# A change to a kernel

A Trainium2 kernel in raw Bass. Each change is traced through the code before it is run; then its result is given, and at the end why.

## The inputs

From the reference program:

~~~python
D_MODEL = 1024
BATCH = 1
SEQ = 256
DEPTH = 2
N_MIXERS = 2
N_CONV_LAYERS = (DEPTH + 1) // 2
N_ATTN_LAYERS = DEPTH // 2
D_FF = 2816
CONV_WIDTH = 3
HEAD_DIM = 64
N_HEADS = D_MODEL // HEAD_DIM
DILATION_GROUPS = ((128, 1), (512, 4), (2048, 16))
N_GROUPS = len(DILATION_GROUPS)
BLOCK = 128
N_BUCKETS = 32
MAX_EXACT = N_BUCKETS // 2
MAX_DISTANCE = 2048
RMS_EPS = 1e-6
NEG_INF = -1e30
DEPTH_2 = 1
RET_HEADS = 4
RET_DK = 128
RET_DV = D_MODEL // RET_HEADS
GDN_HEADS = 4
GDN_DK = 128
GDN_DV = D_MODEL // GDN_HEADS
CHUNK = 64
CONV_K = 4
N_GROUPS_2 = 4
EXPERTS_PER_GROUP = 4
TOP_K = 2
D_FF_EXPERT = 512
ROPE_BASE = 10000.0
NORM_EPS = 1e-6
L2_EPS = 1e-6
N_MOD = 6
RET_QK = RET_HEADS * RET_DK
RET_V = RET_HEADS * RET_DV
GDN_QK = GDN_HEADS * GDN_DK
GDN_V = GDN_HEADS * GDN_DV
IN_WIDTHS = (RET_QK, RET_QK, RET_V, RET_V, GDN_QK, GDN_QK, GDN_V, GDN_V, GDN_HEADS, GDN_HEADS, D_MODEL, D_MODEL)
D_IN = sum(IN_WIDTHS)
F32 = jnp.float32
_drawn_inputs = setup_inputs
def setup_inputs(seed=0):
    out = dict(first_inputs(seed))
    for name, value in second_inputs(seed + 1).items():
        if name != "x":
            out[name + "_2"] = value
    return out
def setup_inputs(seed=0):
    import zlib
    import numpy as np
    out = dict(_drawn_inputs(seed))
    spreads = {}
    factors = {'attn_q_gain': 7.848,
     'attn_k_gain': 7.566,
     'mod_b_2': 4.138,
     'norm_mix_w_2': 8.0,
     'gdn_a_log_2': 4.455,
     'gdn_dt_bias_2': 3.543,
     'gdn_norm_w_2': 8.0,
     'norm_ffn_w_2': 8.0,
     'b_group_2': 8.0,
     'b_router_2': 33.427}
    for name, (base, spread) in spreads.items():
        noise = np.random.default_rng([zlib.crc32(name.encode()), seed]).standard_normal(out[name].shape)
        drawn = base * np.exp(spread * noise) if base else spread * noise
        out[name] = jnp.asarray(drawn.astype(out[name].dtype))
    for name, factor in factors.items():
        out[name] = (out[name] * factor).astype(out[name].dtype)
    return out
~~~

## The kernel

This version passes the check below. Parts that the changes do not touch are left out, as marked.

~~~python
from contextlib import ExitStack
import numpy as np
import concourse.bass as bass
from concourse import mybir
F32 = mybir.dt.float32
F32R = mybir.dt.float32r
ALU = mybir.AluOpType
ACT = mybir.ActivationFunctionType
AX_X = mybir.AxisListType.X
P = 128
T = 256
TT = T // P
D = 1024
# ... lines 14 to 20 left out
HEADS, DH = 16, 64
ATT_G = 3
DILATION = ((128, 1), (512, 4), (2048, 16))
BUCKETS = 32
RH, DK, DV = 4, 128, 256
# ... lines 26 to 52 left out
RQ, RK, RV, RG, GQKV, GZ, GA, GATE_A, GATE_B = 0, 512, 1024, 2048, 3072, 5120, 6144, 6152, 7176
D_IN = 8200
CHUNKS = (("rq", RQ), ("rk", RK), ("rv0", RV), ("rv1", RV + 512),
# ... lines 56 to 59 left out
LEVELS = 7
DIST = 384
def build(nc, a, out):
    with ExitStack() as ctx:
        sems = {}
# ... lines 65 to 79 stand in the diff
            done = 0
            for name, n in steps:
                AT[name], COUNTER[name] = done, counter
                done += n
        def S(name):
            name = COUNTER.get(name, name)
            if name not in sems:
                sems[name] = ctx.enter_context(nc.semaphore(name))
            return sems[name]
# ... lines 89 to 100 left out
        ident = sb("ident", [P, P])
        ones = sb("ones", [P, P])
        eps = sb("eps", [P, 1])
        root = sb("root", [P, 1])
# ... lines 105 to 110 left out
        ps = ctx.enter_context(nc.psum_tensor("ps", [P, 8, 512], F32))
# ... lines 112 to 165 left out
        with ExitStack() as sc:
            gr = sb("gr", [P, TT, D], F32, sc)
            gg = sb("gg", [P, TT, D], F32, sc)
            gqk = sb("gqk", [P, TT, 2, RH, DK], F32, sc)
            gv = sb("gv", [P, TT, RH, DV], F32, sc)
# ... lines 171 to 174 left out
            gnw = sb("gnw", [P, DV], F32, sc)
            sm = sb("sm", [P, 40, 8], F32, sc)
            wab = sb("wab", [P, KT, 8], F32, sc)
            gab = sb("gab", [8, T], F32, sc)
            sig = sb("sig", [P, TT, 512], F32, sc)
# ... lines 180 to 193 left out
            with ExitStack() as s2:
                ldB = sb("ldB", [P, TT, RH, P], F32, s2)
                dec = sb("dec", [P, TT, RH, P], F32, s2)
                amat = sb("amat", [P, TT, RH, P], F32, s2)
                amatT = sb("amatT", [P, TT, RH, P], F32, s2)
                inv = sb("inv", [P, TT, RH, P], F32, s2)
                invT = sb("invT", [P, TT, RH, P], F32, s2)
                ybuf = ldB
                lvl = [sb("lvl", [P, TT, RH, P], F32, s2), amat]
                gT = sb("gT", [P, 2, RH, T], F32, s2)
                qgT = sb("qgT", [P, RH, P], F32, s2)
                wT = sb("wT", [P, RH, P], F32, s2)
        gv_flat = gv[:, :, :, :].rearrange("p t h d -> p t (h d)")
        u_sb = w16[:, 0:2048].rearrange("p (t h d) -> p t h d", t=TT, h=RH)
        s_sb = w16[:, 2048:3072].rearrange("p (h d) -> p h d", h=RH)
        vnew = w16[:, 3072:4096].rearrange("p (h d) -> p h d", h=RH)
# ... lines 210 to 266 left out
        def out_unit(pe, u, o_hi, o_lo, k0, first, last, it=None, per=0):
# ... lines 268 to 271 left out
            for k, t in order:
                for n in range(2):
                    ts, ns = slice(t * P, t * P + P), slice(n * 512, n * 512 + 512)
# ... lines 275 to 279 left out
        def tok_unit(pe, u, half, banks, turn=None):
# ... lines 281 to 283 left out
            for k in range(4):
                kk = 4 * half + k
                wait_pair(pe, turn, kk)
                for t in range(TT):
                    ts = slice(t * P, t * P + P)
# ... lines 289 to 291 left out
        def feat_unit(pe, u, bank, turn=None):
# ... lines 293 to 332 left out
        def turn_act(act, n, scale, shift):
            for k in range(KT):
# ... lines 335 to 338 left out
                else:
                    ins = nc.scalar.activation(val[:, k, :], src, ACT.Identity, scale=scale[:, k:k + 1],
                                               bias=0.0 if shift is None else shift[:, k:k + 1])
# ... lines 342 to 368 left out
        def ffn_sp(sp, f, w_in, w_out, mod_src=None, mod_ring=None, mod_n=0):
# ... lines 370 to 394 left out
            def step(i, it):
# ... lines 396 to 409 left out
        def ffn_act(act, f):
            m = f.mem
            def step(i, it):
# ... lines 413 to 436 left out
        def ffn_dve(dve, f, mod_ring=None, mod_part=None, mod_acc=None, mod_n=0):
# ... lines 438 to 454 left out
            def step(i, it):
# ... lines 456 to 489 left out
        def ffn_pe(pe, f, turn=None):
            m = f.mem
            def step(i, it):
# ... lines 493 to 529 left out
        def add_to_h(dve, last_unit, factor):
            for t in range(TT):
                wait_acc(dve, last_unit, t)
                for n in range(2):
                    hs = h[:, t, n * 512:n * 512 + 512]
# ... lines 535 to 603 left out
        CB = [(0, 1, 2), (3, 4, 5), (6, 7, 0), (1, 2, 3)]
# ... lines 605 to 638 left out
        def conv_dve(dve):
            nc.vector.memset(vpad[:, :, 0:2], 0.0).then_inc(S("conv_pad"), 1)
            dve.wait_ge(S("conv_pad"), 1)
            def mix(i):
                wait_used(dve, U0["conv"] + 3 * i + 2)
                dve.wait_ge(S("conv_c"), i + 1)
                bank = ps[:, CB[i][2], :].rearrange("p (f t) -> p f t", f=2)
# ... lines 646 to 659 left out
                bank = ps[:, CB[i][0], :].rearrange("p (f t) -> p f t", f=2)
# ... lines 661 to 689 left out
        BIAS_PARTS = 12
        def bias_pool(pool):
# ... lines 692 to 695 left out
            step = ATT_G * HEADS // BIAS_PARTS
# ... lines 697 to 716 left out
        def att_pe(pe, n):
# ... lines 718 to 756 left out
            def values(s):
# ... lines 758 to 762 left out
                for g in range(ATT_G):
                    for b in range(nb):
                        c = g * nb + b
                        last = nc.tensor.matmul(ps[:, O[t], (hd % 8) * DH:(hd % 8) * DH + DH], probT[t][:, c * P:c * P + P],
                                                vt[:, g, b, hd * DH:hd * DH + DH], start=(c == 0), stop=(c == ATT_G * nb - 1),
                                                skip_group_check=True)
# ... lines 769 to 783 left out
        def att_act(act, n):
# ... lines 785 to 807 left out
            def exp(s):
# ... lines 809 to 811 left out
                nc.scalar.activation(x, x, ACT.Exp, bias=namax[:, s % 4:s % 4 + 1],
                                     accum_out=asum[:, t, hd:hd + 1]).then_inc(S("att_exp"), 1)
# ... lines 814 to 826 left out
        def att_dve(dve, n):
# ... lines 828 to 860 left out
            def logits(s):
# ... lines 862 to 868 left out
                nc.vector.tensor_tensor_reduce(prob[t][hd % 2][:, :].rearrange("p (g w) -> p g w", g=ATT_G),
                                               src.rearrange("p (g w) -> p g w", g=ATT_G), bt[hd % 2][:, :, T - w:T],
                                               1.0, -3.0e38, ALU.add, ALU.max, amax[:, s % 4:s % 4 + 1]).then_inc(S("att_logit"), 1)
                dve.wait_ge(S("att_logit"), s + 1)
                nc.vector.tensor_scalar(namax[:, s % 4:s % 4 + 1], amax[:, s % 4:s % 4 + 1], -1.0, None, ALU.mult).then_inc(S("att_nmax"), 1)
            def half_out(hf):
                dve.wait_ge(S("att_value"), 16 * (hf + 1))
                hs = slice(8 * hf, 8 * hf + 8)
                nc.vector.reciprocal(arec[:, :, hs], asum[:, :, hs]).then_inc(S("att_rec"), 1)
# ... lines 878 to 903 left out
        def row(i, n=8):
            return sm[:, i, 0:n]
        def th(i):
            return sm[:, i, :].rearrange("p (t h) -> p t h", t=TT)
        def spread(x, n):
            k = x.shape[-1]
            return x.rearrange("p (k o) -> p k o", o=1).to_broadcast([P, k, n])
# ... lines 911 to 921 left out
        def mix_pool(pool):
# ... lines 923 to 934 left out
            for lv in range(1, LEVELS):
                for t in range(TT):
                    if lv == 1:
                        pool.wait_ge(S("gd_at_copy"), AT["gd_at_copy"] + 2)
                        pool.wait_ge(S("gd_inv0"), AT["gd_inv0"] + 4)
                    if lv >= 3:
                        pool.wait_ge(S("gd_y"), 2 * (lv - 3) + t + 1)
                    nc.gpsimd.tensor_tensor(lvl[lv % 2][:, t, :, :], amatT[:, t, :, :],
                                            levT[:, lv:lv + 1, :].to_broadcast([P, RH, P]), ALU.mult).then_inc(S("gd_lvl"), 1)
# ... lines 944 to 946 left out
        def mix_proj_pe(pe, n):
# ... lines 948 to 956 left out
            for c in range(len(CHUNKS)):
                if c == 2:
                    pe.wait_ge(S("gab_sb"), 1)
                    for t in range(TT):
                        last = nc.tensor.transpose(ps[:, 5, t * 8:t * 8 + 8], gab[:, t * P:t * P + P], ident[0:8, 0:8])
                    last.then_inc(S("gab_mm"), 1)
                if c >= 2:
                    pe.wait_ge(S("proj_copy"), 2 * (c - 1))
# ... lines 965 to 969 left out
                    ret_turn_pe(pe)
                if c == 6:
                    ret_scores_pe(pe)
                if c == 7:
# ... lines 974 to 979 stand in the diff
                wait_used(act, U0["mix"] + m)
                if m >= 2:
                    act.wait_ge(S("gc_conv"), m - 1)
                else:
                    act.wait_ge(S("gd_pad"), 2)
                nc.scalar.activation(xpad[m % 2][:, :, GDN_TAPS - 1:T + GDN_TAPS - 1],
                                     ps[:, m % CB2, :].rearrange("p (f t) -> p f t", f=2), ACT.Copy).then_inc(S("gc_copy"), 1)
# ... lines 987 to 989 left out
            for m in range(8):
# ... lines 991 to 995 left out
                if m == 5:
                    const_wait(act)
                    nc.scalar.activation(wab_hi[:, :, :], wab[:, :, :], ACT.Copy).then_inc(S("wab_hi"), 1)
            def post(c):
                kind = CHUNKS[c][0]
                half = int(kind[2]) if len(kind) == 3 else 0
                hs = slice(half * 512, half * 512 + 512)
                wait_used(act, U0["mix"] + 8 + 2 * c + 1)
                if kind[:2] in ("ga", "gb") and kind not in ("ga0",):
                    act.wait_ge(S("sig_used"), {"ga1": 1, "gb0": 2, "gb1": 3}[kind])
                for t in range(TT):
# ... lines 1007 to 1009 left out
                    nc.scalar.activation(dst, ps[:, 2 * (c % 2) + t, :], func).then_inc(S("proj_copy"), 1)
            for c in range(len(CHUNKS)):
# ... lines 1012 to 1017 left out
                if c == 1:
                    silu(7)
                    act.wait_ge(S("gab_T"), 1)
                    nc.scalar.activation(gab[:, :], ps[0:8, 4, 0:T], ACT.Copy).then_inc(S("gab_sb"), 1)
# ... lines 1022 to 1025 left out
                if c == 4:
                    gdn_copy_act(act)
                if c == 6:
                    ret_copy_act(act)
                if c == 8:
# ... lines 1031 to 1036 stand in the diff
                dve.wait_ge(S("gc_copy"), m + 1)
                if m:
                    dve.wait_ge(S("gc_silu"), m)
                for tap in range(GDN_TAPS):
                    if tap:
                        dve.wait_ge(S("gc_tap"), 6 * m + 2 * tap)
                    for f in range(2):
# ... lines 1044 to 1047 left out
                        else:
                            ins = nc.vector.scalar_tensor_tensor(cacc2[:, f, :], x, w, cacc2[:, f, :], ALU.mult, ALU.add)
# ... lines 1050 to 1060 left out
            def gate(c):
                kind = CHUNKS[c][0]
                half = int(kind[2])
                dst = (gr if kind[:2] == "ga" else gg)[:, :, half * 512:half * 512 + 512]
                dve.wait_ge(S("proj_copy"), 2 * c + 2)
                nc.vector.tensor_tensor(dst, dst, sig[:, :, :], ALU.mult).then_inc(S("sig_used"), 1)
            for c in range(len(CHUNKS)):
# ... lines 1068 to 1072 left out
                if c >= 2 and CHUNKS[c - 2][0][:2] in ("ga", "gb"):
                    gate(c - 2)
# ... lines 1075 to 1081 left out
                    gdn_copy_dve(dve)
                if c == 7:
                    ret_decay_dve(dve)
                if c == 9:
                    dve.wait_ge(S("sig_used"), 2)
# ... lines 1087 to 1098 stand in the diff
            for x in range(2):
                pe.wait_ge(S("rope_done"), 2 * x + 2)
                src = rot[:, x * 1024:x * 1024 + 1024].rearrange("p (t h d) -> p t h d", t=TT, h=RH)
                for hd in range(RH):
                    for t in range(TT):
                        c = (hd % 2) * T + t * P
                        last = nc.tensor.transpose(ps[:, 4 + 2 * x + hd // 2, c:c + P], src[:, t, hd, :], ident[:, :])
                last.then_inc(S("ret_turned"), 1)
        def ret_scores_pe(pe):
            pe.wait_ge(S("ret_qkT"), AT["ret_qkT"] + 4)
            for hd in range(RH):
                q, k = qrT[:, 0, hd, :], qrT[:, 1, hd, :]
                nc.tensor.matmul(ps[:, 4 + hd, 0:T], k[:, 0:P], q, start=True, stop=True, skip_group_check=True)
                nc.tensor.matmul(ps[:, 4 + hd, T:T + P], k[:, P:T], q[:, P:T], start=True, stop=True,
                                 skip_group_check=True).then_inc(S("ret_score"), 1)
# ... lines 1114 to 1122 left out
        def ret_copy_act(act):
            for x in range(2):
                act.wait_ge(S("ret_turned"), AT["ret_turned"] + x + 1)
                for b in range(2):
                    nc.scalar.activation(qrT[:, x, 2 * b:2 * b + 2, :].rearrange("p h t -> p (h t)"), ps[:, 4 + 2 * x + b, :],
                                         ACT.Copy).then_inc(S("ret_qkT"), 1)
# ... lines 1129 to 1131 left out
        def sums(act, banks, ss, tag, junk):
            for t in range(TT):
                for hd in range(RH):
                    i = t * RH + hd
                    if i:
                        act.wait_ge(S(tag + "_ss"), AT[tag + "_ss"] + i)
                    nc.scalar.activation(junk[:, 0:DV], ps[:, banks[t][hd // 2], (hd % 2) * DV:(hd % 2) * DV + DV], ACT.Square,
                                         accum_out=sm[:, ss, i:i + 1]).then_inc(S(tag + "_ss"), 1)
            act.wait_ge(S(tag + "_ss"), AT[tag + "_ss"] + 8)
            nc.scalar.activation(row(ss + 1), row(ss), ACT.Sqrt, bias=eps[:, 0:1], scale=1.0 / DV).then_inc(S(tag + "_rms"), 1)
        def normed(dve, banks, ss, tag, dst):
            dve.wait_ge(S(tag + "_rms"), AT[tag + "_rms"] + 1)
            nc.vector.reciprocal(row(ss + 2), row(ss + 1)).then_inc(S(tag + "_rstd"), 1)
            dve.wait_ge(S(tag + "_rstd"), AT[tag + "_rstd"] + 1)
            for t in range(TT):
                for hd in range(RH):
                    i = t * RH + hd
                    d = dst[:, t, hd * DV:hd * DV + DV]
                    nc.vector.scalar_tensor_tensor(d, ps[:, banks[t][hd // 2], (hd % 2) * DV:(hd % 2) * DV + DV],
                                                   sm[:, ss + 2, i:i + 1], d, ALU.mult, ALU.mult).then_inc(S(tag + "_y"), 1)
        def rope_dve(dve, x):
            dve.wait_ge(S("proj_copy"), 2 * x + 2)
            src = rqk[:, x, :, :].rearrange("p t (h c d) -> p t h c d", h=RH, c=2)
            dst = rot[:, x * 1024:x * 1024 + 1024].rearrange("p (t h c d) -> p t h c d", t=TT, h=RH, c=2)
            for c in range(2):
# ... lines 1157 to 1164 left out
                nc.vector.tensor_tensor(dst[:, :, :, c, :].rearrange("p t h d -> p (t h) d"),
                                        rtmp[:, 0, :, :, :].rearrange("p t h d -> p (t h) d"),
                                        rtmp[:, 1, :, :, :].rearrange("p t h d -> p (t h) d"),
                                        ALU.add if c else ALU.subtract).then_inc(S("rope_done"), 1)
# ... lines 1169 to 1173 left out
        GO = {0: (2, 3), 1: (4, 7)}
        def heads(fn):
            for hd in range(RH):
                last = fn(hd, slice(hd * P, hd * P + P))
            return last
        def gdn_turn_pe(pe, t):
# ... lines 1180 to 1185 left out
            for f in range(16):
                ins = nc.tensor.transpose(ps[:, 4 + f // 4, (f % 4) * P:(f % 4) * P + P], cfeat[:, f, t * P:t * P + P], ident[:, :])
            ins.then_inc(S("gd_turned"), 1)
        def gdn_gates_pe(pe):
            pe.wait_ge(S("ret_y"), AT["ret_y"] + 8)
            pe.wait_ge(S("gd_ldb"), AT["gd_ldb"] + 1)
            for t in range(TT):
                nc.tensor.matmul(ps[:, 7, t * 4:t * 4 + 4], tri[:, :], sm[:, LD, t * 4:t * 4 + 4], start=True, stop=True, skip_group_check=True)
            nc.tensor.matmul(ps[:, 7, 16:20], ones[:, :], sm[:, LD, 0:4], start=True, stop=True, skip_group_check=True).then_inc(S("gd_gc"), 1)
# ... lines 1195 to 1208 stand in the diff
                heads(lambda hd, c: nc.tensor.matmul(ps[:, t, c], gT[:, 1, hd, ts], gT[:, 1, hd, ts], start=True, stop=True,
# ... lines 1210 to 1229 stand in the diff
                    pe.wait_ge(S("gd_lvl"), 2 * (lv - 1) + t + 1)
                    if lv > 1:
                        pe.wait_ge(S(f"gd_upd{t}"), 2 * (lv - 1))
# ... lines 1233 to 1275 stand in the diff
            act.wait_ge(S("gd_x"), AT["gd_x"] + 2)
            nc.scalar.activation(row(GABS), row(GX), ACT.Abs).then_inc(S("gd_abs"), 1)
            act.wait_ge(S("gd_abs"), AT["gd_abs"] + 1)
            nc.scalar.activation(row(GEXP), row(GABS), ACT.Exp, scale=-1.0).then_inc(S("gd_exp"), 1)
            nc.scalar.activation(row(EA, 4), row(ALOG, 4), ACT.Exp).then_inc(S("gd_exp"), 1)
            nc.scalar.activation(th(BETA), ps[:, 5, 0:16].rearrange("p (t c) -> p t c", t=TT)[:, :, 4:8], ACT.Sigmoid).then_inc(S("gd_beta"), 1)
        def gdn_copy_act(act):
            act.wait_ge(S("gd_turned"), AT["gd_turned"] + 1)
            for x in range(2):
                nc.scalar.activation(flat(gqk[:, 0, x, :, :]), ps[:, 4 + x, :], ACT.Copy).then_inc(S("gd_tok0"), 1)
            for x in range(2):
                nc.scalar.activation(flat(gv[:, 0, 2 * x:2 * x + 2, :]), ps[:, 6 + x, :], ACT.Copy).then_inc(S("gd_tok0"), 1)
        def gdn_norm_act(act):
            act.wait_ge(S("ret_y"), AT["ret_y"] + 8)
            for t in range(TT):
                if t:
                    act.wait_ge(S("gd_tok1"), AT["gd_tok1"] + 4)
                else:
                    act.wait_ge(S("gd_tok0"), AT["gd_tok0"] + 2)
# ... lines 1295 to 1301 stand in the diff
            nc.scalar.activation(row(EGC), row(GC), ACT.Exp).then_inc(S("gd_egc"), 1)
            act.wait_ge(S("gd_gld"), AT["gd_gld"] + 1)
            nc.scalar.activation(row(EGL, 4), row(GLD, 4), ACT.Exp).then_inc(S("gd_egc"), 1)
# ... lines 1305 to 1327 stand in the diff
            act.wait_ge(S("gd_w"), AT["gd_w"] + 1)
            nc.scalar.activation(flat(wT[:, :, :]), ps[:, 4, :], ACT.Copy).then_inc(S("gd_w_copy"), 1)
# ... lines 1330 to 1337 stand in the diff
                nc.vector.tensor_tensor(th(GX)[:, t, :], ps[:, 5, t * 8:t * 8 + 4], row(DTB, 4), ALU.add).then_inc(S("gd_x"), 1)
        def gdn_decay_dve(dve):
            steps = [0]
            def then(ins):
                steps[0] += 1
# ... lines 1343 to 1345 left out
            then(nc.vector.tensor_scalar(row(DEN), row(GEXP), 2.0, None, ALU.add))
            then(nc.vector.reciprocal(row(REC), row(DEN)))
            then(nc.vector.tensor_tensor(row(SFR), row(GEXP), row(REC), ALU.mult))
            then(nc.vector.tensor_tensor(row(SQ), row(SFR), row(SFR), ALU.mult))
            then(nc.vector.tensor_scalar(row(POLY), row(SQ), 1.0 / 17, None, ALU.mult))
            for n in (15, 13, 11, 9, 7, 5, 3):
                then(nc.vector.scalar_tensor_tensor(row(POLY), row(POLY), 1.0 / n, row(SQ), ALU.add, ALU.mult))
            then(nc.vector.scalar_tensor_tensor(row(LNP), row(POLY), 1.0, row(SFR), ALU.add, ALU.mult))
            then(nc.vector.tensor_scalar(row(RELU), row(GX), 0.0, None, ALU.max))
            then(nc.vector.scalar_tensor_tensor(row(SP_), row(LNP), 2.0, row(RELU), ALU.mult, ALU.add))
            for t in range(TT):
                then(nc.vector.scalar_tensor_tensor(th(LD)[:, t, :], th(SP_)[:, t, :], -1.0, row(EA, 4), ALU.mult, ALU.mult))
        def gdn_copy_dve(dve):
            dve.wait_ge(S("gd_turned"), AT["gd_turned"] + 2)
            for x in range(2):
                nc.vector.tensor_copy(flat(gqk[:, 1, x, :, :]), ps[:, 4 + x, :]).then_inc(S("gd_tok1"), 1)
            for x in range(2):
                nc.vector.tensor_copy(flat(gv[:, 1, 2 * x:2 * x + 2, :]), ps[:, 6 + x, :]).then_inc(S("gd_tok1"), 1)
        def gdn_norm_dve(dve):
            dve.wait_ge(S("ret_y"), AT["ret_y"] + 8)
            nc.vector.tensor_copy(ldB[:, :, :, :].rearrange("p t h n -> p (t h) n"), spread(row(LD), P)).then_inc(S("gd_ldb"), 1)
            for t in range(TT):
# ... lines 1368 to 1374 stand in the diff
            nc.vector.tensor_scalar(sm[:, QRSTD0:QRSTD0 + 2, 0:4], sm[:, QRSTD0:QRSTD0 + 2, 0:4], DK ** -0.5, None,
                                    ALU.mult).then_inc(S("gd_rstd"), 1)
            dve.wait_ge(S("gd_rstd"), AT["gd_rstd"] + 2)
            dve.wait_ge(S("gd_tok0"), AT["gd_tok0"] + 4)
            dve.wait_ge(S("gd_tok1"), AT["gd_tok1"] + 4)
            for t in range(TT):
                v = gqk[:, t, :, :, :].rearrange("p x h n -> p (x h) n")
                nc.vector.tensor_tensor(v, v, spread(sm[:, QRSTD0 + t, :], DK), ALU.mult).then_inc(S("gd_l2"), 1)
            dve.wait_ge(S("gd_gc"), AT["gd_gc"] + 1)
            nc.vector.tensor_copy(row(GC), ps[:, 7, 0:8]).then_inc(S("gd_gc_copy"), 1)
            nc.vector.tensor_copy(row(GL, 4), ps[:, 7, 16:20]).then_inc(S("gd_gc_copy"), 1)
            dve.wait_ge(S("gd_gc_copy"), AT["gd_gc_copy"] + 2)
            nc.vector.tensor_tensor(row(GLD, 4), row(GL, 4), row(GC, 4), ALU.subtract).then_inc(S("gd_gld"), 1)
            for t in range(TT):
                dve.wait_ge(S("gd_gb"), AT["gd_gb"] + t + 1)
                for hd in range(RH):
                    i = t * RH + hd
                    nc.vector.tensor_scalar(dec[:, t, hd, :], ps[:, 5 + t, hd * P:hd * P + P], sm[:, GC, i:i + 1], 0.0,
                                            ALU.subtract, ALU.max).then_inc(S("gd_rel"), 1)
            for t in range(TT):
# ... lines 1395 to 1400 stand in the diff
                dve.wait_ge(S("gd_kk"), AT["gd_kk"] + t + 1)
                for hd in range(RH):
# ... lines 1403 to 1422 stand in the diff
            for t in range(TT):
                nc.vector.tensor_tensor(invT[:, t, :, :], amatT[:, t, :, :], levT[:, 0:1, :].to_broadcast([P, RH, P]),
                                        ALU.mult).then_inc(S("gd_off0"), 1)
            dve.wait_ge(S("gd_off0"), AT["gd_off0"] + 4)
# ... lines 1427 to 1434 stand in the diff
                    dve.wait_ge(S("gd_ty"), 2 * (lv - 1) + t + 1)
                    if lv > 1:
# ... lines 1437 to 1455 stand in the diff
            return rt[:, RT[name], 0:TT * n] if TT * n <= 20 else rt[:, RT[name]:RT[name] + 2, :].rearrange("p a n -> p (a n)")[:, 0:TT * n]
        def R2(name, n):
            return R(name, n).rearrange("p (t n) -> p t n", t=TT)
        def moe_pool(pool):
            pool.wait_ge(S("h_ready"), 14)
            loads = [(rw[:, :, 0:4], a["w_group"].rearrange("o (k p) n -> p (o k) n", p=P)),
                     (rw[:, :, 4:20], a["w_router"].rearrange("o (k p) n -> p (o k) n", p=P)),
                     (rb[:, 0:4], a["b_group"].to_broadcast([P, 4])),
                     (rb[:, 4:20], a["b_router"].rearrange("o g e -> o (g e)").to_broadcast([P, 16])),
                     (io4[:, :], a["iota4"]), (sel[:, :, :], a["select"]),
                     (now[:, :], a["norm_out_w"].rearrange("(o n) -> o n", o=1).to_broadcast([P, D]))]
            for dst, src in loads:
                pool.dma_start(dst, src).then_inc(S("moe_const"), 16)
        def router_act(act):
            act.wait_ge(S("moe_const"), 112)
            nc.scalar.activation(rw_hi[:, :, :], rw[:, :, :], ACT.Copy).then_inc(S("rw_hi"), 1)
        def router_act2(act):
            act.wait_ge(S("rt_T"), 1)
            nc.scalar.activation(logT[:, :], ps[0:20, 3, 0:T], ACT.Copy).then_inc(S("rt_logT"), 1)
            act.wait_ge(S("rt_gx"), 2)
            nc.scalar.activation(R("ge", 4), R("gx", 4), ACT.Exp).then_inc(S("rt_exp"), 1)
        def router_act3(act):
            act.wait_ge(S("rt_sx"), 2)
            nc.scalar.activation(R("se", 4), R("sx", 4), ACT.Exp).then_inc(S("rt_exp"), 1)
            for i in range(2):
                act.wait_ge(S("comb_bcast"), i + 1)
                for b in range(0, 4, 2):
                    nc.scalar.activation(flat(combB[:, 8 * i + 2 * b:8 * i + 2 * b + 2, :]), ps[:, ACC[b], :], ACT.Copy).then_inc(S("comb_even"), 1)
# ... lines 1484 to 1514 left out
        def router_dve2(dve, unit):
# ... lines 1516 to 1543 left out
                then(nc.vector.tensor_reduce(R2("sm", 4)[:, t, :], epick[:, t, :, :].rearrange("p g e -> p e g"), AX_X, ALU.add))
            then(nc.vector.tensor_reduce(R("m3", 1), R2("sm", 4), AX_X, ALU.max))
            nc.vector.tensor_tensor(R2("sx", 4), R2("sm", 4), bc(R("m3", 1), 4), ALU.subtract).then_inc(S("rt_sx"), 2)
# ... lines 1547 to 1560 left out
            for t in range(TT):
                nc.vector.tensor_tensor(comb[:, t, :].rearrange("p (g e) -> p g e", g=GROUPS), bc(R2("oh", 4)[:, t, :], EPG),
                                        R2("w", 4)[:, t:t + 1, :].to_broadcast([P, GROUPS, EPG]), ALU.mult).then_inc(S("comb_ready"), 1)
# ... lines 1564 to 1803 left out
~~~

## The check

Each version is built for the chip and then run in the instruction-level simulator with its race detector on. The run must end, and the outputs must be finite and agree with the reference within bounds. A version can fail by a data race, a semaphore race, a deadlock, NaN or inf, wrong values, a read of memory that it has not written, or a refusal by the build. The simulator fills memory that was never written with NaN and refuses most reads of bytes that still belong to an earlier tile.

## Change 1, to the kernel above

~~~diff
--- before.py
+++ after.py
@@ -65,15 +65,15 @@
         ORDER = {
             "mix_scalar": (("gd_abs", 1), ("gd_exp", 2), ("gd_beta", 1), ("gd_tok0", 4), ("ret_qkT", 4), ("ret_ss", 8), ("ret_rms", 1),
                            ("gd_sq", 2), ("gd_rms", 1), ("gd_egc", 2), ("gd_decay", 2), ("gd_qkT", 4), ("gd_at_copy", 2),
-                           ("gd_qkT2", 2), ("gd_qg_copy", 1), ("gd_y_copy", 2 * (LEVELS - 1)), ("gd_u_copy0", 2), ("gd_w_copy", 1),
-                           ("gd_s_copy", 2), ("go_ss", 8), ("go_rms", 1)),
+                           ("gd_u_copy0", 2), ("gd_w_copy", 1),
+                           ("gd_s_copy", 2), ("go_ss", 8), ("go_rms", 2)),
             "mix_vector": (("gd_x", 2), ("gd_small", 17), ("gd_tok1", 4), ("ret_decayed", 8), ("ret_rstd", 1), ("ret_y", 8),
                            ("gd_ldb", 1), ("gd_ss", 2), ("gd_rstd", 2), ("gd_l2", 2), ("gd_gc_copy", 2), ("gd_gld", 1), ("gd_rel", 8),
-                           ("gd_mask", 2), ("gd_a", 8), ("gd_qkd", 2), ("gd_qg", 1), ("gd_bg", 1), ("gd_kg", 2), ("gd_off0", 4),
-                           ("gd_inv0", 4), ("gd_vb", 2), ("gd_u_copy1", 2), ("gd_vnew", 2), ("go_rstd", 1), ("go_y", 8), ("merged", 2)),
+                           ("gd_mask", 2), ("gd_a", 8), ("gd_off0", 4), ("gd_inv0", 4), ("gd_u_copy1", 2), ("go_rstd0", 1), ("go_y0", 4), ("gd_vnew", 2),
+                           ("go_rstd1", 1), ("go_y1", 4)),
             "mix_tensor": (("gd_turned", 2), ("ret_turned", 2), ("ret_score", 4), ("ret_out", 1), ("gd_gc", 1), ("gd_gb", 2),
-                           ("gd_qk_turned", 1), ("gd_kk", 2), ("gd_qk", 2), ("gd_at", 2), ("gd_qk_t", 2), ("gd_qg_t", 1), ("gd_u", 2),
-                           ("gd_w", 1), ("gd_s", 1), ("gd_ws", 1), ("gd_out", 1)),
+                           ("gd_qk_turned", 1), ("gd_kk", 2), ("gd_qk", 2), ("gd_at", 2), ("gd_u", 2), ("gd_w", 1), ("gd_s", 1),
+                           ("gd_out0", 1), ("gd_ws", 1), ("gd_out1", 1)),
         }
         AT, COUNTER = {}, {}
         for counter, steps in ORDER.items():
@@ -974,6 +974,8 @@
                     ret_out_pe(pe)
                 if c == 10:
                     gdn_gates_pe(pe)
+                if c == 11:
+                    gdn_qk_turn_pe(pe)
             pe.wait_ge(S("proj_copy"), 2 * len(CHUNKS))
         def mix_proj_act(act):
             def copy(m):
@@ -1031,6 +1033,8 @@
                     ret_act(act)
                 if c == 10:
                     gdn_norm_act(act)
+                if c == 11:
+                    gdn_decay_act(act)
             post(len(CHUNKS) - 1)
         def mix_proj_dve(dve):
             def conv(m):
@@ -1087,12 +1091,18 @@
                     normed(dve, RO, RSS, "ret", gr)
                 if c == 10:
                     gdn_norm_dve(dve)
-            gate(len(CHUNKS) - 1)
+                if c == 11:
+                    gdn_decay2_dve(dve)
+        def gate_gdn_dve(dve, step):
+            if step == 0:
+                hs = slice(512, 1024)
+                dve.wait_ge(S("proj_copy"), 2 * len(CHUNKS))
+                nc.vector.tensor_tensor(gg[:, :, hs], gg[:, :, hs], sig[:, :, :], ALU.mult).then_inc(S("sig_used"), 1)
+                return
             dve.wait_ge(S("sig_used"), 4)
-            for t in range(TT):
-                v = gg[:, t, :].rearrange("p (h d) -> p h d", h=RH)
-                nc.vector.tensor_tensor(v, v, gnw[:, :].rearrange("p (o d) -> p o d", o=1).to_broadcast([P, RH, DV]),
-                                        ALU.mult).then_inc(S("gg_ready"), 1)
+            v = gg[:, step - 1, :].rearrange("p (h d) -> p h d", h=RH)
+            nc.vector.tensor_tensor(v, v, gnw[:, :].rearrange("p (o d) -> p o d", o=1).to_broadcast([P, RH, DV]),
+                                    ALU.mult).then_inc(S("gg_ready"), 1)
         RO = {0: (4, 5), 1: (6, 7)}
         def ret_turn_pe(pe):
             pe.wait_ge(S("gd_tok1"), AT["gd_tok1"] + 4)
@@ -1195,14 +1205,16 @@
             for t in range(TT):
                 heads(lambda hd, c: nc.tensor.matmul(ps[:, 5 + t, c], ldB[:, t, hd, :], tri[:, :], start=True, stop=True,
                                                      skip_group_check=True)).then_inc(S("gd_gb"), 1)
-        def gdn_pe(pe):
+        def gdn_qk_turn_pe(pe):
             pe.wait_ge(S("gd_l2"), AT["gd_l2"] + 2)
+            pe.wait_ge(S("gd_rel"), AT["gd_rel"] + 8)
             for x in range(2):
                 for hd in range(RH):
                     for t in range(TT):
                         c = (hd % 2) * T + t * P
-                        ins = nc.tensor.transpose(ps[:, 2 * x + hd // 2, c:c + P], gqk[:, t, x, hd, :], ident[:, :])
+                        ins = nc.tensor.transpose(ps[:, 4 + 2 * x + hd // 2, c:c + P], gqk[:, t, x, hd, :], ident[:, :])
             ins.then_inc(S("gd_qk_turned"), 1)
+        def gdn_pe(pe):
             pe.wait_ge(S("gd_qkT"), AT["gd_qkT"] + 4)
             for t in range(TT):
                 ts = slice(t * P, t * P + P)
@@ -1210,20 +1222,12 @@
                                                      skip_group_check=True)).then_inc(S("gd_kk"), 1)
             for t in range(TT):
                 ts = slice(t * P, t * P + P)
-                heads(lambda hd, c: nc.tensor.matmul(ps[:, 2 + t, c], gT[:, 0, hd, ts], gT[:, 1, hd, ts], start=True, stop=True,
+                heads(lambda hd, c: nc.tensor.matmul(ps[:, 6 + t, c], gT[:, 0, hd, ts], gT[:, 1, hd, ts], start=True, stop=True,
                                                      skip_group_check=True)).then_inc(S("gd_qk"), 1)
-            pe.wait_ge(S("gd_gc_copy"), AT["gd_gc_copy"] + 2)
             for t in range(TT):
                 pe.wait_ge(S("gd_a"), AT["gd_a"] + 4 * t + 4)
-                heads(lambda hd, c: nc.tensor.transpose(ps[:, (4, 7)[t], c], amat[:, t, hd, :], ident[:, :])).then_inc(S("gd_at"), 1)
-            for t in range(TT):
-                pe.wait_ge(S("gd_qkd"), AT["gd_qkd"] + t + 1)
-                heads(lambda hd, c: nc.tensor.transpose(ps[:, 5 + t, c], dec[:, t, hd, :], ident[:, :])).then_inc(S("gd_qk_t"), 1)
-            pe.wait_ge(S("gd_qg"), AT["gd_qg"] + 1)
-            heads(lambda hd, c: nc.tensor.transpose(ps[:, 3, c], gqk[:, 1, 0, hd, :], ident[:, :])).then_inc(S("gd_qg_t"), 1)
-            pe.wait_ge(S("gd_qg_copy"), AT["gd_qg_copy"] + 1)
+                heads(lambda hd, c: nc.tensor.transpose(ps[:, 4 + t, c], amat[:, t, hd, :], ident[:, :])).then_inc(S("gd_at"), 1)
             pe.wait_ge(S("gd_at_copy"), AT["gd_at_copy"] + 2)
-            pe.wait_ge(S("gd_qkT2"), AT["gd_qkT2"] + 2)
             pe.wait_ge(S("gd_inv0"), AT["gd_inv0"] + 4)
             for lv in range(1, LEVELS):
                 for t in range(TT):
@@ -1233,43 +1237,54 @@
                     heads(lambda hd, c: nc.tensor.matmul(ps[:, t, c], lvl[lv % 2][:, t, hd, :], inv[:, t, hd, :], start=True, stop=True,
                                                          skip_group_check=True)).then_inc(S("gd_y"), 1)
                 for t in range(TT):
-                    pe.wait_ge(S("gd_y_copy"), AT["gd_y_copy"] + 2 * (lv - 1) + t + 1)
+                    pe.wait_ge(S("gd_y_copy"), 2 * (lv - 1) + t + 1)
                     heads(lambda hd, c: nc.tensor.matmul(ps[:, 2 + t, c], invT[:, t, hd, :], ybuf[:, t, hd, :], start=True, stop=True,
                                                          skip_group_check=True))
                     heads(lambda hd, c: nc.tensor.matmul(ps[:, 4 + t, c], ybuf[:, t, hd, :], invT[:, t, hd, :], start=True, stop=True,
                                                          skip_group_check=True)).then_inc(S("gd_ty"), 1)
+                if lv == 2:
+                    for t in range(TT):
+                        pe.wait_ge(S("gd_qkd"), t + 1)
+                        heads(lambda hd, c: nc.tensor.transpose(ps[:, 6 + t, c], dec[:, t, hd, :], ident[:, :])).then_inc(S("gd_qk_t"), 1)
+                if lv == 4:
+                    pe.wait_ge(S("gd_qg"), 1)
+                    pe.wait_ge(S("gd_qkT2"), 2)
+                    heads(lambda hd, c: nc.tensor.transpose(ps[:, 6, c], gqk[:, 1, 0, hd, :], ident[:, :])).then_inc(S("gd_qg_t"), 1)
             for t in range(TT):
                 pe.wait_ge(S(f"gd_upd{t}"), 2 * (LEVELS - 1))
-            pe.wait_ge(S("gd_vb"), AT["gd_vb"] + 2)
-            pe.wait_ge(S("gd_kg"), AT["gd_kg"] + 2)
+            pe.wait_ge(S("gd_vb"), 2)
+            pe.wait_ge(S("gd_kg"), 2)
+            pe.wait_ge(S("gd_qg_copy"), 1)
+            def wide(bank, hd):
+                return ps[:, bank, (hd % 2) * DV:(hd % 2) * DV + DV]
             for t in range(TT):
                 for hd in range(RH):
-                    ins = nc.tensor.matmul(ps[:, 2 * t + hd // 2, (hd % 2) * DV:(hd % 2) * DV + DV], invT[:, t, hd, :], gv[:, t, hd, :],
-                                           start=True, stop=True, skip_group_check=True)
+                    ins = nc.tensor.matmul(wide(2 * t + hd // 2, hd), invT[:, t, hd, :], gv[:, t, hd, :], start=True, stop=True,
+                                           skip_group_check=True)
                 ins.then_inc(S("gd_u"), 1)
             heads(lambda hd, c: nc.tensor.matmul(ps[:, 4, c], gqk[:, 1, 1, hd, :], invT[:, 1, hd, :], start=True, stop=True,
                                                  skip_group_check=True)).then_inc(S("gd_w"), 1)
             pe.wait_ge(S("gd_u_copy0"), AT["gd_u_copy0"] + 2)
             for hd in range(RH):
-                ins = nc.tensor.matmul(ps[:, 5 + hd // 2, (hd % 2) * DV:(hd % 2) * DV + DV], gqk[:, 0, 1, hd, :], u_sb[:, 0, hd, :],
-                                       start=True, stop=True, skip_group_check=True)
+                ins = nc.tensor.matmul(wide(5 + hd // 2, hd), gqk[:, 0, 1, hd, :], u_sb[:, 0, hd, :], start=True, stop=True,
+                                       skip_group_check=True)
             ins.then_inc(S("gd_s"), 1)
+            pe.wait_ge(S("gd_u_copy1"), AT["gd_u_copy1"] + 2)
+            for hd in range(RH):
+                ins = nc.tensor.matmul(wide(GO[0][hd // 2], hd), dec[:, 0, hd, :], u_sb[:, 0, hd, :], start=True, stop=True,
+                                       skip_group_check=True)
+            ins.then_inc(S("gd_out0"), 1)
             pe.wait_ge(S("gd_w_copy"), AT["gd_w_copy"] + 1)
             pe.wait_ge(S("gd_s_copy"), AT["gd_s_copy"] + 2)
             for hd in range(RH):
-                ins = nc.tensor.matmul(ps[:, hd // 2, (hd % 2) * DV:(hd % 2) * DV + DV], wT[:, hd, :], s_sb[:, hd, :],
-                                       start=True, stop=True, skip_group_check=True)
+                ins = nc.tensor.matmul(wide(hd // 2, hd), wT[:, hd, :], s_sb[:, hd, :], start=True, stop=True, skip_group_check=True)
             ins.then_inc(S("gd_ws"), 1)
-            pe.wait_ge(S("gd_u_copy1"), AT["gd_u_copy1"] + 2)
             for hd in range(RH):
-                nc.tensor.matmul(ps[:, GO[0][hd // 2], (hd % 2) * DV:(hd % 2) * DV + DV], dec[:, 0, hd, :], u_sb[:, 0, hd, :],
-                                 start=True, stop=True, skip_group_check=True)
-            pe.wait_ge(S("gd_vnew"), AT["gd_vnew"] + 2)
-            for hd in range(RH):
-                dst = ps[:, GO[1][hd // 2], (hd % 2) * DV:(hd % 2) * DV + DV]
-                nc.tensor.matmul(dst, qgT[:, hd, :], s_sb[:, hd, :], start=True, stop=False, skip_group_check=True)
-                ins = nc.tensor.matmul(dst, dec[:, 1, hd, :], vnew[:, hd, :], start=False, stop=True, skip_group_check=True)
-            ins.then_inc(S("gd_out"), 1)
+                if hd == 0:
+                    pe.wait_ge(S("gd_vnew"), AT["gd_vnew"] + 2)
+                nc.tensor.matmul(wide(GO[1][hd // 2], hd), qgT[:, hd, :], s_sb[:, hd, :], start=True, stop=False, skip_group_check=True)
+                ins = nc.tensor.matmul(wide(GO[1][hd // 2], hd), dec[:, 1, hd, :], vnew[:, hd, :], start=False, stop=True, skip_group_check=True)
+            ins.then_inc(S("gd_out1"), 1)
         def flat(x):
             return x.rearrange("p h n -> p (h n)")
         def gdn_act(act):
@@ -1295,7 +1310,7 @@
                 sq = (inv, invT)[t]
                 nc.scalar.activation(sq[:, :, :, :].rearrange("p t h n -> p (t h n)"), gqk[:, t, :, :, :].rearrange("p x h n -> p (x h n)"),
                                      ACT.Square).then_inc(S("gd_sq"), 1)
-        def gdn_act2(act):
+        def gdn_decay_act(act):
             act.wait_ge(S("gd_ss"), AT["gd_ss"] + 2)
             nc.scalar.activation(sm[:, QRMS0:QRMS0 + 2, :], sm[:, QSS0:QSS0 + 2, :], ACT.Sqrt, bias=eps[:, 0:1], scale=1.0).then_inc(S("gd_rms"), 1)
             act.wait_ge(S("gd_gc_copy"), AT["gd_gc_copy"] + 2)
@@ -1305,23 +1320,27 @@
             for t in range(TT):
                 act.wait_ge(S("gd_rel"), AT["gd_rel"] + 4 * t + 4)
                 nc.scalar.activation(dec[:, t, :, :], dec[:, t, :, :], ACT.Exp, scale=-1.0).then_inc(S("gd_decay"), 1)
+        def gdn_act2(act):
             act.wait_ge(S("gd_qk_turned"), AT["gd_qk_turned"] + 1)
-            for x in range(2):
+            for x in (1, 0):
                 for b in range(2):
-                    nc.scalar.activation(gT[:, x, 2 * b:2 * b + 2, :].rearrange("p h t -> p (h t)"), ps[:, 2 * x + b, :],
+                    nc.scalar.activation(gT[:, x, 2 * b:2 * b + 2, :].rearrange("p h t -> p (h t)"), ps[:, 4 + 2 * x + b, :],
                                          ACT.Copy).then_inc(S("gd_qkT"), 1)
             for t in range(TT):
                 act.wait_ge(S("gd_at"), AT["gd_at"] + t + 1)
-                nc.scalar.activation(flat(amatT[:, t, :, :]), ps[:, (4, 7)[t], :], ACT.Copy).then_inc(S("gd_at_copy"), 1)
-            for t in range(TT):
-                act.wait_ge(S("gd_qk_t"), AT["gd_qk_t"] + t + 1)
-                nc.scalar.activation(flat(dec[:, t, :, :]), ps[:, 5 + t, :], ACT.Copy).then_inc(S("gd_qkT2"), 1)
-            act.wait_ge(S("gd_qg_t"), AT["gd_qg_t"] + 1)
-            nc.scalar.activation(flat(qgT[:, :, :]), ps[:, 3, :], ACT.Copy).then_inc(S("gd_qg_copy"), 1)
+                nc.scalar.activation(flat(amatT[:, t, :, :]), ps[:, 4 + t, :], ACT.Copy).then_inc(S("gd_at_copy"), 1)
             for lv in range(1, LEVELS):
                 for t in range(TT):
                     act.wait_ge(S("gd_y"), 2 * (lv - 1) + t + 1)
                     nc.scalar.activation(flat(ybuf[:, t, :, :]), ps[:, t, :], ACT.Copy).then_inc(S("gd_y_copy"), 1)
+                if lv == 3:
+                    for t in range(TT):
+                        act.wait_ge(S("gd_qk_t"), t + 1)
+                        nc.scalar.activation(flat(dec[:, t, :, :]), ps[:, 6 + t, :], ACT.Copy).then_inc(S("gd_qkT2"), 1)
+                if lv == 5:
+                    act.wait_ge(S("gd_qg_t"), 1)
+                    nc.scalar.activation(flat(qgT[:, :, :]), ps[:, 6, :], ACT.Copy).then_inc(S("gd_qg_copy"), 1)
+            nc.scalar.activation(root[:, :], eps[:, :], ACT.Sqrt)
             act.wait_ge(S("gd_u"), AT["gd_u"] + 1)
             for b in range(2):
                 nc.scalar.activation(flat(u_sb[:, 0, 2 * b:2 * b + 2, :]), ps[:, b, :], ACT.Copy).then_inc(S("gd_u_copy0"), 1)
@@ -1330,8 +1349,16 @@
             act.wait_ge(S("gd_s"), AT["gd_s"] + 1)
             for b in range(2):
                 nc.scalar.activation(flat(s_sb[:, 2 * b:2 * b + 2, :]), ps[:, 5 + b, :], ACT.Copy).then_inc(S("gd_s_copy"), 1)
-            act.wait_ge(S("gd_out"), AT["gd_out"] + 1)
-            sums(act, GO, OSS, "go", amat[:, 0, :, :].rearrange("p h n -> p (h n)"))
+            for t in range(TT):
+                act.wait_ge(S(f"gd_out{t}"), AT[f"gd_out{t}"] + 1)
+                for hd in range(RH):
+                    i = t * RH + hd
+                    nc.scalar.activation(amat[:, t, hd:hd + 2, :].rearrange("p h n -> p (h n)") if hd < RH - 1 else flat(amat[:, t, 0:2, :]),
+                                         ps[:, GO[t][hd // 2], (hd % 2) * DV:(hd % 2) * DV + DV], ACT.Square,
+                                         accum_out=sm[:, OSS, i:i + 1]).then_inc(S("go_ss"), 1)
+                    act.wait_ge(S("go_ss"), AT["go_ss"] + i + 1)
+                ts = slice(t * RH, t * RH + RH)
+                nc.scalar.activation(sm[:, OSS + 1, ts], sm[:, OSS, ts], ACT.Sqrt, bias=eps[:, 0:1], scale=1.0 / DV).then_inc(S("go_rms"), 1)
         def gdn_dve(dve):
             dve.wait_ge(S("gab_mm"), 1)
             for t in range(TT):
@@ -1368,7 +1395,7 @@
                 dve.wait_ge(S("gd_sq"), AT["gd_sq"] + t + 1)
                 nc.vector.tensor_reduce(sm[:, QSS0 + t, :], (inv, invT)[t][:, :, :, :].rearrange("p t h n -> p (t h) n"), AX_X,
                                         ALU.add).then_inc(S("gd_ss"), 1)
-        def gdn_dve2(dve):
+        def gdn_decay2_dve(dve):
             dve.wait_ge(S("gd_rms"), AT["gd_rms"] + 1)
             nc.vector.reciprocal(sm[:, QRSTD0:QRSTD0 + 2, :], sm[:, QRMS0:QRMS0 + 2, :]).then_inc(S("gd_rstd"), 1)
             dve.wait_ge(S("gd_rstd"), AT["gd_rstd"] + 1)
@@ -1395,6 +1422,7 @@
                 dve.wait_ge(S("gd_decay"), AT["gd_decay"] + t + 1)
                 nc.vector.tensor_tensor(dec[:, t, :, :], dec[:, t, :, :],
                                         incl[:, :].rearrange("p (o n) -> p o n", o=1).to_broadcast([P, RH, P]), ALU.mult).then_inc(S("gd_mask"), 1)
+        def gdn_dve2(dve):
             dve.wait_ge(S("gd_mask"), AT["gd_mask"] + 2)
             dve.wait_ge(S("gd_beta"), AT["gd_beta"] + 1)
             for t in range(TT):
@@ -1403,20 +1431,9 @@
                     i = t * RH + hd
                     nc.vector.scalar_tensor_tensor(amat[:, t, hd, :], ps[:, t, hd * P:hd * P + P], sm[:, BETA, i:i + 1],
                                                    dec[:, t, hd, :], ALU.mult, ALU.mult).then_inc(S("gd_a"), 1)
-            for t in range(TT):
-                dve.wait_ge(S("gd_qk"), AT["gd_qk"] + t + 1)
+            eye = ident[:, :].rearrange("p (o n) -> p o n", o=1).to_broadcast([P, RH, P])
+            for t in range(TT):
                 dve.wait_ge(S("gd_a"), AT["gd_a"] + 4 * t + 4)
-                nc.vector.tensor_tensor(flat(dec[:, t, :, :]), ps[:, 2 + t, :], flat(dec[:, t, :, :]), ALU.mult).then_inc(S("gd_qkd"), 1)
-            dve.wait_ge(S("gd_egc"), AT["gd_egc"] + 2)
-            dve.wait_ge(S("gd_qk_turned"), AT["gd_qk_turned"] + 1)
-            nc.vector.tensor_tensor(gqk[:, 1, 0, :, :], gqk[:, 1, 0, :, :], spread(sm[:, EGC, 4:8], DK), ALU.mult).then_inc(S("gd_qg"), 1)
-            nc.vector.tensor_tensor(row(BG), row(BETA), row(EGC), ALU.mult).then_inc(S("gd_bg"), 1)
-            nc.vector.tensor_tensor(gqk[:, 0, 1, :, :], gqk[:, 0, 1, :, :], spread(row(EGL, 4), DK), ALU.mult).then_inc(S("gd_kg"), 1)
-            dve.wait_ge(S("gd_bg"), AT["gd_bg"] + 1)
-            nc.vector.tensor_tensor(gqk[:, 1, 1, :, :], gqk[:, 1, 1, :, :], spread(sm[:, BG, 4:8], DK), ALU.mult).then_inc(S("gd_kg"), 1)
-            eye = ident[:, :].rearrange("p (o n) -> p o n", o=1).to_broadcast([P, RH, P])
-            dve.wait_ge(S("gd_a"), AT["gd_a"] + 8)
-            for t in range(TT):
                 nc.vector.tensor_tensor(inv[:, t, :, :], amat[:, t, :, :],
                                         lev1[:, :].rearrange("p (o n) -> p o n", o=1).to_broadcast([P, RH, P]), ALU.mult).then_inc(S("gd_off0"), 1)
             dve.wait_ge(S("gd_at_copy"), AT["gd_at_copy"] + 2)
@@ -1427,8 +1444,24 @@
             for m in (inv, invT):
                 for t in range(TT):
                     nc.vector.scalar_tensor_tensor(m[:, t, :, :], m[:, t, :, :], -1.0, eye, ALU.mult, ALU.add).then_inc(S("gd_inv0"), 1)
-            for t in range(TT):
-                nc.vector.tensor_tensor(gv[:, t, :, :], gv[:, t, :, :], spread(sm[:, BETA, 4 * t:4 * t + 4], DV), ALU.mult).then_inc(S("gd_vb"), 1)
+            def beside(lv):
+                if lv == 1:
+                    for t in range(TT):
+                        dve.wait_ge(S("gd_qk"), AT["gd_qk"] + t + 1)
+                        nc.vector.tensor_tensor(flat(dec[:, t, :, :]), ps[:, 6 + t, :], flat(dec[:, t, :, :]), ALU.mult).then_inc(S("gd_qkd"), 1)
+                if lv == 2:
+                    dve.wait_ge(S("gd_egc"), AT["gd_egc"] + 2)
+                    nc.vector.tensor_tensor(gqk[:, 1, 0, :, :], gqk[:, 1, 0, :, :], spread(sm[:, EGC, 4:8], DK), ALU.mult).then_inc(S("gd_qg"), 1)
+                    nc.vector.tensor_tensor(row(BG), row(BETA), row(EGC), ALU.mult).then_inc(S("gd_bg"), 1)
+                    nc.vector.tensor_tensor(gqk[:, 0, 1, :, :], gqk[:, 0, 1, :, :], spread(row(EGL, 4), DK), ALU.mult).then_inc(S("gd_kg"), 1)
+                if lv == 3:
+                    dve.wait_ge(S("gd_bg"), 1)
+                    nc.vector.tensor_tensor(gqk[:, 1, 1, :, :], gqk[:, 1, 1, :, :], spread(sm[:, BG, 4:8], DK), ALU.mult).then_inc(S("gd_kg"), 1)
+                    gate_gdn_dve(dve, 0)
+                if lv in (4, 5):
+                    t = lv - 4
+                    nc.vector.tensor_tensor(gv[:, t, :, :], gv[:, t, :, :], spread(sm[:, BETA, 4 * t:4 * t + 4], DV), ALU.mult).then_inc(S("gd_vb"), 1)
+                    gate_gdn_dve(dve, t + 1)
             dve.wait_ge(S("gd_inv0"), AT["gd_inv0"] + 4)
             for lv in range(1, LEVELS):
                 for t in range(TT):
@@ -1437,19 +1470,29 @@
                         dve.wait_ge(S(f"gd_upd{t}"), 2 * (lv - 1))
                     nc.vector.tensor_tensor(flat(inv[:, t, :, :]), flat(inv[:, t, :, :]), ps[:, 2 + t, :], ALU.subtract).then_inc(S(f"gd_upd{t}"), 1)
                     nc.vector.tensor_tensor(flat(invT[:, t, :, :]), flat(invT[:, t, :, :]), ps[:, 4 + t, :], ALU.subtract).then_inc(S(f"gd_upd{t}"), 1)
+                beside(lv)
             dve.wait_ge(S("gd_u"), AT["gd_u"] + 2)
             for b in range(2):
                 nc.vector.tensor_copy(flat(u_sb[:, 1, 2 * b:2 * b + 2, :]), ps[:, 2 + b, :]).then_inc(S("gd_u_copy1"), 1)
+            normed_gdn(dve, 0)
             dve.wait_ge(S("gd_u_copy1"), AT["gd_u_copy1"] + 2)
             dve.wait_ge(S("gd_ws"), AT["gd_ws"] + 1)
             for b in range(2):
                 nc.vector.tensor_tensor(flat(vnew[:, 2 * b:2 * b + 2, :]), flat(u_sb[:, 1, 2 * b:2 * b + 2, :]), ps[:, b, :],
                                         ALU.subtract).then_inc(S("gd_vnew"), 1)
+            normed_gdn(dve, 1)
+        def normed_gdn(dve, t):
+            ts = slice(t * RH, t * RH + RH)
+            dve.wait_ge(S("go_rms"), AT["go_rms"] + t + 1)
+            nc.vector.reciprocal(sm[:, OSS + 2, ts], sm[:, OSS + 1, ts]).then_inc(S(f"go_rstd{t}"), 1)
+            dve.wait_ge(S(f"go_rstd{t}"), AT[f"go_rstd{t}"] + 1)
             dve.wait_ge(S("gg_ready"), 2)
-            normed(dve, GO, OSS, "go", gg)
-            dve.wait_ge(S("go_y"), AT["go_y"] + 8)
-            for t in range(TT):
-                nc.vector.tensor_tensor(gr[:, t, :], gr[:, t, :], gg[:, t, :], ALU.add).then_inc(S("merged"), 1)
+            for hd in range(RH):
+                d = gg[:, t, hd * DV:hd * DV + DV]
+                nc.vector.scalar_tensor_tensor(d, ps[:, GO[t][hd // 2], (hd % 2) * DV:(hd % 2) * DV + DV],
+                                               sm[:, OSS + 2, t * RH + hd:t * RH + hd + 1], d, ALU.mult, ALU.mult).then_inc(S(f"go_y{t}"), 1)
+            dve.wait_ge(S(f"go_y{t}"), AT[f"go_y{t}"] + 4)
+            nc.vector.tensor_tensor(gr[:, t, :], gr[:, t, :], gg[:, t, :], ALU.add).then_inc(S("merged"), 1)
         RT = {n: i for i, n in enumerate(("gl", "el", "gm", "gx", "ge", "gs", "gtop", "eq", "idx", "imin", "oh", "pr", "sx",
                                           "sm", "se", "rest", "m3", "oh2", "den", "w", "io16"))}
         def R(name, n):
~~~

### Trace

1. Hunks in order.
- ORDER: `mix_scalar` loses `gd_qkT2`, `gd_qg_copy`, `gd_y_copy`, and `go_rms` grows to 2. `mix_vector` loses `gd_qkd`, `gd_qg`, `gd_bg`, `gd_kg`, `gd_vb`, `merged`, and splits `go_rstd`/`go_y` per t around `gd_vnew`. `mix_tensor` loses `gd_qk_t`, `gd_qg_t` and splits `gd_out`.
- Projection PE, ACT and DVE: at c == 11 they call `gdn_qk_turn_pe`, `gdn_decay_act`, `gdn_decay2_dve`.
- `gate_gdn_dve`: the last gate and the gnw scaling, as steps 0, 1, 2.
- `gdn_qk_turn_pe`: transposes into banks 4..7, with a new wait on `gd_rel`.
- `gdn_pe`: qk goes to banks 6, 7 and amatT to 4, 5. The dec transposes move to lv 2 and the qg transpose to lv 4 (bank 6). Output t=0 comes before ws.
- `gdn_act2`: gT copied from banks 4..7, dec copied at lv 3, qgT at lv 5, an added Sqrt into `root`, and per-t sums into amat.
- `gdn_dve2`: `beside(lv)`, `normed_gdn(dve, 0)` before vnew and `normed_gdn(dve, 1)` after.

2. Do the early transposes overwrite live data in banks 4..7? The gate matmuls wait `ret_y + 8`, so the retention outputs in 4..7 are read out. `gd_gb` fills banks 5 and 6, read by the eight `gd_rel` instructions. Bank 7 is read by `gd_gc_copy`, which stands before `gd_rel` on the same DVE counter, and DVE itself waits for it. `pe.wait_ge(S("gd_rel"), AT["gd_rel"] + 8)` covers both. The projection chunk copies read only `2 * (c % 2) + t`, banks 0..3, which are separate.

3. Can c == 11 deadlock? ACT's decay part needs `gd_ss` and `gd_gc_copy`. DVE's part needs `gd_rms` from ACT, then `gd_gc` and `gd_gb` from PE's c == 10 call. PE's turn needs `gd_l2` and `gd_rel`. ACT issues rms before waiting for gc_copy, so the chain is rms → rstd → l2 → gc_copy → egc → rel → decay → mask. No edge points back.

4. The new banks in `gdn_pe`. The wait on `gd_qkT + 4` means ACT has read banks 4..7 before kk (0, 1) and qk (6, 7) are written. The amatT transposes use 4 and 5 and are read by `gd_at_copy`, for which PE waits `+ 2` before lv 1 writes `4 + t`. gT is copied x = 1 first, but the count of 4 makes that order harmless.

5. Trips of the level loop. lv 1: PE writes y to 0, 1, ACT copies to ybuf with its private semaphore at 1, 2, PE writes ty to 2..5, DVE updates, then `beside(1)` waits `gd_qk` and multiplies dec by banks 6, 7. lv 2: PE waits `gd_qkd` 1, 2 and transposes dec into 6, 7. lv 3: ACT waits `gd_qk_t` 1, 2 and copies dec; DVE's `beside(3)` waits `gd_bg` 1 and runs the last gate. lv 4: PE waits `gd_qg` 1 and `gd_qkT2` 2, then reuses bank 6. lv 5: ACT copies qgT. At lv 6 nothing is added. The names taken out of ORDER now have private semaphores and are waited by plain numbers, starting from 0. Each wait's producer comes before it in its own engine's order.

6. Are gv, gqk and gg ready after the loop? PE waits `gd_vb` 2, `gd_kg` 2, `gd_qg_copy` 1. `gg_ready` reaches 2 at lv 5, step 2. Step 1 waits `sig_used` 4, and step 0 raised it at lv 3. These close, on condition that the other three gates raise 3; part of the lines around them is left out.

7. The `merged` name. It is removed from ORDER, so `S("merged")` becomes a semaphore of its own, raised to 2. Its reader is in left-out lines; whether it indexes `AT["merged"]` cannot be seen, so nothing is concluded.

8. The DVE counter tail. The issue order is gd_u_copy1 (2), go_rstd0 (1), go_y0 (4), gd_vnew (2), go_rstd1 (1), go_y1 (4). The ORDER list has the same sequence. PE's tail is gd_u 2, gd_w, gd_s, gd_out0, gd_ws, gd_out1, again the listed sequence.

9. The ACT counter tail. Offsets: 1+2+1+4+4+8+1 = 21 before gd_sq, then 2+1+2+2+4+2+2+1+2 = 18, so AT["go_ss"] = 39. ORDER has `("go_ss", 8), ("go_rms", 2)`, so AT["go_rms"] = 47. Does the issue order match? The loop issues, for t = 0, four `go_ss` increments (counter 40, 41, 42, 43) and then one `go_rms` (44). For t = 1 it issues four more (45..48) and `go_rms` (49). The list assumes eight and then two, so the order is interleaved against the table.

10. What does DVE wait for? `normed_gdn(dve, 0)` executes `dve.wait_ge(S("go_rms"), AT["go_rms"] + t + 1)`, that is counter >= 48. After t = 0 the counter stands at 44. Four more increments are needed, and those are the t = 1 `go_ss` ones, behind ACT's `act.wait_ge(S(f"gd_out{t}"), ...)` for `gd_out1`.

11. Who raises `gd_out1`? PE, after `pe.wait_ge(S("gd_vnew"), AT["gd_vnew"] + 2)`. The `gd_vnew` increments are issued by DVE only after `normed_gdn(dve, 0)` returns. DVE's own counter has stopped at the end of gd_u_copy1, so PE's threshold cannot be met by something else: it lies past go_rstd0 and go_y0 as well. The cycle is DVE waits ACT 48, ACT waits PE gd_out1, PE waits DVE gd_vnew. The counter `mix_scalar` has no other producer between 44 and 48 on ACT.

12. The same mismatch at t = 1: after i = 4, the wait for 39 + 5 = 44 is already met by the t = 0 Sqrt, so the overlapping junk write of i = 5, and later the Sqrt's read of the i = 7 sum, would be unordered. ACT never gets to t = 1, so this is masked by the cycle.

13. Other tail accesses. Output t=0 writes banks 2, 3 after `gd_u_copy1 + 2`; ws writes 0, 1 after `gd_w_copy`, which stands behind `gd_u_copy0` on the ACT counter; output t=1 uses 4 and 7, and bank 4 was read before `gd_w_copy`. The t = 0 junk slices of amat overlap, but a wait follows each, and amat as `lvl[1]` was last read at lv 5. No earlier race appears.

14. Weighing. The early moves are guarded and the level loop proceeds. The table offset for `go_rms` does not fit the interleaved increments, and the three-engine cycle forms on every schedule, ahead of the t = 1 hazard. The unseen reader of `merged` is the remaining uncertainty. The forecast is a hang at `normed_gdn(dve, 0)`.

Verdict before the run: it deadlocks (chance of passing: 3 in 100).

### Result

The version deadlocked.

~~~text
DeadlockException: Deadlock detected!
simulate(): machine quiescent with 50 timeline(s) still parked — deadlock:
  core 0 I-11390: parked on SemWait { wait: SyncWait { sync_type: semaphore, id: 129, ant_name: Some("mix_vector"), wait_mode: sem_ge_imm, wait_value: Some(85), wait_reg: None }, receive_overhead_ns: 29 }
  core 0 I-1147: parked on SemWait { wait: SyncWait { sync_type: semaphore, id: 110, ant_name: Some("h_ready"), wait_mode: sem_ge_imm, wait_value: Some(14), wait_reg: None }, receive_overhead_ns: 8 }
  core 0 I-2503: parked on SemWait { wait: SyncWait { sync_type: semaphore, id: 164, ant_name: Some("mix_tensor"), wait_mode: sem_ge_imm, wait_value: Some(26), wait_reg: None }, receive_overhead_ns: 8 }
[cut]
~~~

## Trying a fix

Steps 9 to 12 already found this fault. In the printed part of the cut message, PE waits for `mix_vector` 85, `gd_vnew + 2`, and ACT for `mix_tensor` 26, `gd_out1 + 1`. DVE's 48 is not shown. The counter table must follow ACT's order: four sums, one root, twice.

~~~diff
--- before.py
+++ after.py
@@ -67,5 +67,5 @@
                            ("gd_sq", 2), ("gd_rms", 1), ("gd_egc", 2), ("gd_decay", 2), ("gd_qkT", 4), ("gd_at_copy", 2),
                            ("gd_u_copy0", 2), ("gd_w_copy", 1),
-                           ("gd_s_copy", 2), ("go_ss", 8), ("go_rms", 2)),
+                           ("gd_s_copy", 2), ("go_ss0", 4), ("go_rms0", 1), ("go_ss1", 4), ("go_rms1", 1)),
             "mix_vector": (("gd_x", 2), ("gd_small", 17), ("gd_tok1", 4), ("ret_decayed", 8), ("ret_rstd", 1), ("ret_y", 8),
                            ("gd_ldb", 1), ("gd_ss", 2), ("gd_rstd", 2), ("gd_l2", 2), ("gd_gc_copy", 2), ("gd_gld", 1), ("gd_rel", 8),
@@ -1356,8 +1356,8 @@
                     nc.scalar.activation(amat[:, t, hd:hd + 2, :].rearrange("p h n -> p (h n)") if hd < RH - 1 else flat(amat[:, t, 0:2, :]),
                                          ps[:, GO[t][hd // 2], (hd % 2) * DV:(hd % 2) * DV + DV], ACT.Square,
-                                         accum_out=sm[:, OSS, i:i + 1]).then_inc(S("go_ss"), 1)
-                    act.wait_ge(S("go_ss"), AT["go_ss"] + i + 1)
+                                         accum_out=sm[:, OSS, i:i + 1]).then_inc(S(f"go_ss{t}"), 1)
+                    act.wait_ge(S(f"go_ss{t}"), AT[f"go_ss{t}"] + hd + 1)
                 ts = slice(t * RH, t * RH + RH)
-                nc.scalar.activation(sm[:, OSS + 1, ts], sm[:, OSS, ts], ACT.Sqrt, bias=eps[:, 0:1], scale=1.0 / DV).then_inc(S("go_rms"), 1)
+                nc.scalar.activation(sm[:, OSS + 1, ts], sm[:, OSS, ts], ACT.Sqrt, bias=eps[:, 0:1], scale=1.0 / DV).then_inc(S(f"go_rms{t}"), 1)
         def gdn_dve(dve):
             dve.wait_ge(S("gab_mm"), 1)
@@ -1484,5 +1484,5 @@
         def normed_gdn(dve, t):
             ts = slice(t * RH, t * RH + RH)
-            dve.wait_ge(S("go_rms"), AT["go_rms"] + t + 1)
+            dve.wait_ge(S(f"go_rms{t}"), AT[f"go_rms{t}"] + 1)
             nc.vector.reciprocal(sm[:, OSS + 2, ts], sm[:, OSS + 1, ts]).then_inc(S(f"go_rstd{t}"), 1)
             dve.wait_ge(S(f"go_rstd{t}"), AT[f"go_rstd{t}"] + 1)
~~~

DVE now waits for 44 and then 49, the values that ACT reaches after each `Sqrt`. The first lets `gd_vnew` and `gd_out1` follow, so the cycle opens. ACT's waits at t = 1 become 45 to 48, which also orders the overlapping scratch writes and the last sum. The total stays 49 and no semaphore is added. The remaining risk is code after the hang, above all the unseen reader of `merged`; the build raised no missing-name error for it. Chance of passing: 85 in 100.

The patched version passed the check.

The pass confirms that the cycle is gone and that no other fault is left in the patched version in the simulator; the patched version was not run on a chip. The patch cures the fault: DVE can start on t = 0 while `gd_out1` is still outstanding, so the overlap that the change set out to gain is kept and nothing is given up. The renamed `go_ss` waits, which mend step 12's hazard, were never tested alone.

## Why change 1 failed

An offset in a shared counter holds only if the increments that the engine issues before that step add up to it, and the step's own increments then follow without another step's between them. The rule comes from the code: `AT[name], COUNTER[name] = done, counter` with `done += n` adds up the listed counts, and `S` hands every name listed under one counter the same semaphore.

Before the change, `sums` issued all the squares and then a single Sqrt, as its table said, and one wait on `gd_out` stood ahead of them all. A chip would hang too, since the semaphore waits themselves form the cycle (not run).

The trace in hindsight. The forecast was right. Steps 9 to 11 decided it, and they hold.

Step 12's second fault, waits at t = 1 met too early, is real in the failing code but masked by the cycle. The patched version lacks it. Steps 6 and 7 leaned on left-out lines; the pass settles for the simulator that the three other gates and the removal of `merged` from `ORDER` are harmless.

To carry over. When several steps share one counter through a table of offsets and a change splits a loop so that two of them alternate, write out the increments in the order of issue and compare each wait's absolute value, taken from the table, with the count that the engine reaches at the awaited increment. A value that is too high can deadlock, and one that is too low lets the wait pass early.
